# A change to a kernel

A Trainium2 kernel in raw Bass. Each change is traced through the code before it is run; then its result is given, and at the end why.

## The inputs

From the reference program:

~~~python
D_MODEL = 1024
BATCH = 1
SEQ = 256
DEPTH = 1
HEAD_DIM = 64
MIX_WIDTH = D_MODEL
A_HEADS = (MIX_WIDTH // 2) // HEAD_DIM
A_KV_HEADS = 2
B_HEADS = (MIX_WIDTH - A_HEADS * HEAD_DIM) // HEAD_DIM
B_KV_HEADS = 2
A_W = A_HEADS * HEAD_DIM
A_KV_W = A_KV_HEADS * HEAD_DIM
B_W = B_HEADS * HEAD_DIM
B_KV_W = B_KV_HEADS * HEAD_DIM
IN_WIDTH = A_W + 2 * A_KV_W + B_W + 2 * B_KV_W
Q_BLOCK = 128
WINDOW = 128
GRID_W = 64
ROPE_THETA = 10000.0
REL_BUCKETS = 32
REL_MAX_DIST = 128
N_GROUPS = 4
EXPERTS_PER_GROUP = 8
TOP_K = 2
D_EXPERT = D_MODEL // 2
EPS = 1e-6
NEG_INF = -1e30
kernel_name = "hymba_axial_window_hmoe_encoder"
_drawn_inputs = setup_inputs
def setup_inputs(seed: int = 0) -> dict:
    key = jax.random.key(seed)
    ks = jax.random.split(key, 20)
    L, D, F = DEPTH, D_MODEL, D_EXPERT
    G, E = N_GROUPS, EXPERTS_PER_GROUP
    nrm = lambda k, shape, scale: jax.random.normal(k, shape, jnp.float32) * scale
    return {
        "x": nrm(ks[0], (BATCH, SEQ, D), 1.0),
        "norm1_g": 1.0 + nrm(ks[1], (L, D), 0.02),
        "w_in": nrm(ks[2], (L, D, IN_WIDTH), D ** -0.5),
        "qn_g": 1.0 + nrm(ks[3], (L, HEAD_DIM), 0.02),
        "kn_g": 1.0 + nrm(ks[4], (L, HEAD_DIM), 0.02),
        "sink": nrm(ks[5], (L, B_HEADS), 0.5),
        "rel_bias": nrm(ks[6], (REL_BUCKETS, B_HEADS), 0.5),
        "gnorm_a": 1.0 + nrm(ks[7], (L, A_W), 0.02),
        "gnorm_b": 1.0 + nrm(ks[8], (L, B_W), 0.02),
        "w_o": nrm(ks[9], (L, MIX_WIDTH, D), MIX_WIDTH ** -0.5),
        "norm2_g": 1.0 + nrm(ks[10], (L, D), 0.02),
        "w_group": nrm(ks[11], (L, D, G), D ** -0.5),
        "b_group": nrm(ks[12], (L, G), 0.01),
        "w_expert": nrm(ks[13], (L, D, G * E), D ** -0.5),
        "b_expert": nrm(ks[14], (L, G * E), 0.01),
        "w_gate": nrm(ks[15], (L, G, E, D, F), D ** -0.5),
        "w_up": nrm(ks[16], (L, G, E, D, F), D ** -0.5),
        "w_down": nrm(ks[17], (L, G, E, F, D), F ** -0.5),
        "final_g": 1.0 + nrm(ks[18], (D,), 0.02),
    }
def setup_inputs(seed=0):
    import zlib
    import numpy as np
    out = dict(_drawn_inputs(seed))
    spreads = {}
    factors = {'kn_g': 4.1,
     'sink': 8.0,
     'gnorm_a': 9.588,
     'gnorm_b': 10.763,
     'b_group': 26.473,
     'b_expert': 34.55,
     'final_g': 8.332,
     'norm2_g': 4.556}
    for name, (base, spread) in spreads.items():
        noise = np.random.default_rng([zlib.crc32(name.encode()), seed]).standard_normal(out[name].shape)
        drawn = base * np.exp(spread * noise) if base else spread * noise
        out[name] = __import__('jax').numpy.asarray(drawn.astype(out[name].dtype))
    for name, factor in factors.items():
        out[name] = (out[name] * factor).astype(out[name].dtype)
    return out
~~~

## The kernel

This version passes the check below. Parts that the changes do not touch are left out, as marked.

~~~python
from contextlib import ExitStack
import numpy as np
import concourse.bass as bass
from concourse import mybir
F32 = mybir.dt.float32
I32 = mybir.dt.int32
BF16 = mybir.dt.bfloat16
ALU = mybir.AluOpType
ACT = mybir.ActivationFunctionType
AX_X = mybir.AxisListType.X
P = 128
D = 1024
S = 256
TT = S // P
HD = 64
KC = D // P
IN_W = 1536
WINDOW = 128
BUCKETS = 32
GRID_W = 64
GROUPS, PER_GROUP = 4, 8
EXPERTS = GROUPS * PER_GROUP
F = D // 2
FC = F // P
EPS = 1e-6
NEG = -1e30
CAP = 64
PAIRS = EXPERTS // 2
SLOT = 4096
RING = 9
FIRST_FILL = 5
BODY = 3
TRIPS = (PAIRS - 1) // BODY
LAST_DOWN = FIRST_FILL + 6 * (PAIRS - 1) + 4
C_ID, C_UP, C_ONE, C_IOTA = 0, 128, 256, 384
C_COS = C_IOTA + CAP
C_SIN = C_COS + TT * HD
C_ORD = C_SIN + TT * HD
C_ALL = C_ORD + 8
def shape_constants():
    c = np.zeros((P, C_ALL), np.float32)
    c[:, C_ID:C_ID + P] = np.eye(P)
    c[:, C_UP:C_UP + P] = np.triu(np.ones((P, P)), 1)
    c[:, C_ONE:C_ONE + P] = 1.0
    c[:, C_IOTA:C_IOTA + CAP] = np.arange(1, CAP + 1)
    half = HD // 2
    inv = np.float32(10000.0) ** (-np.arange(0, half, 2, dtype=np.float32) / np.float32(half))
    row = np.repeat(np.arange(S // GRID_W), GRID_W).astype(np.float32)[:, None] * inv
    col = np.tile(np.arange(GRID_W), S // GRID_W).astype(np.float32)[:, None] * inv
    ang = np.concatenate([row, row, col, col], -1).reshape(TT, P, HD).transpose(1, 0, 2)
    sign = np.tile(np.repeat(np.array([-1.0, 1.0], np.float32), half // 2), 2)
    c[:, C_COS:C_COS + TT * HD] = np.cos(ang).reshape(P, -1)
    c[:, C_SIN:C_SIN + TT * HD] = (np.sin(ang) * sign).reshape(P, -1)
    c[:, C_ORD:C_ORD + 8] = np.arange(8, 0, -1)
    rel = 2 * P - 1 - np.arange(4 * P)
    n = np.abs(rel)
    nb = BUCKETS // 2
    far = nb // 2 + (np.log(np.maximum(n, 1).astype(np.float32) / np.float32(nb // 2))
                     / np.float32(np.log(WINDOW / (nb // 2))) * np.float32(nb - nb // 2)).astype(np.int32)
    bucket = np.where(rel > 0, nb, 0) + np.where(n < nb // 2, n, np.minimum(far, nb - 1))
    onehot = (np.arange(BUCKETS)[:, None] == bucket[None, :]).astype(np.float32)
    return c, onehot
def bcast(ap, axis, n):
    v = ap.unsqueeze(axis)
    shape = list(v.shape)
    shape[axis] = n
    return v.broadcast_to(shape)
def fill_slot(f):
    return f % RING
def fill_count(f):
    return f // RING + (0 if f % RING < 3 else 1)
def build_encoder(nc, x, norm1_g, w_in, qn_g, kn_g, sink, rel_bias, gnorm_a, gnorm_b, w_o, norm2_g,
                  w_group, b_group, w_expert, b_expert, w_gate, w_up, w_down, final_g, consts, onehot, out):
    bias_line = nc.dram_tensor("bias_line", [8, 4 * P], F32, kind="Internal").ap()
# ... lines 75 to 78 left out
    gate_e = w_gate[0].rearrange("g e (p c) f -> (g e) p (c f)", p=P)
    up_e = w_up[0].rearrange("g e (p c) f -> (g e) p (c f)", p=P)
    down_e = w_down[0].rearrange("g e (c p) d -> (g e) p c d", p=P)
    with ExitStack() as ctx:
        def sb(name, cols, dt=F32, parts=P):
            return ctx.enter_context(nc.sbuf_tensor(name, [parts, cols], dt))
        def sem(name):
            return ctx.enter_context(nc.semaphore(name))
        ring = sb("ring", RING * SLOT)
        h = sb("h", TT * D)[:].rearrange("p (t d) -> p t d", t=TT)
        region_x = sb("region_x", 2048)
# ... lines 90 to 103 left out
        order8 = cst[:, C_ORD:C_ORD + 8]
        slots = [ring[:, s * SLOT:(s + 1) * SLOT] for s in range(RING)]
        w_in_sb = ring[:, 0:KC * IN_W].rearrange("p (c n) -> p c n", c=KC)
        w_o_sb = ring[:, 3 * SLOT:5 * SLOT].rearrange("p (c n) -> p c n", c=KC)
        early = slots[3]
        bias_sb = early[:, 0:3072].rearrange("p (h j) -> p h j", h=8)
        rope_c = early[:, 3072:3328].rearrange("p (a t d) -> p a t d", a=2, t=TT)
# ... lines 111 to 117 left out
        o_junk = g2b[:, 768:1024].bitcast(BF16)
        xT = region_x[:].rearrange("p (c t) -> p c t", c=KC)
        o_sb = region_x[:].rearrange("p (t d) -> p t d", t=TT)
        hTr = region_x[:].rearrange("p (c t) -> p c t", c=KC)
        xgT = region_x[:, 0:1024].rearrange("p (c s) -> p c s", c=KC)
        y_slots = region_x[:, 1024:2048]
        qk = region_q[:].rearrange("p (t b d) -> p t b d", t=TT, b=20)
# ... lines 125 to 131 left out
        qkT = region_t[:].rearrange("p (b t) -> p b t", b=10)
        hn = region_t[:, 0:2048].rearrange("p (t c k) -> p t c k", t=TT, c=KC)
        v_sb = region_v[:].rearrange("p (t h d) -> p t h d", t=TT, h=4)
        probs = region_p[:].rearrange("p (b l k) -> p b l k", b=2, l=4)
# ... lines 136 to 142 left out
        gT = sb("gT", 24)
        router_w = region_t[:, 2048:2048 + KC * 36].rearrange("p (c n) -> p c n", c=KC)
        router_b = sb("router_b", 36)
        sink_b = sb("sink_b", 8)
# ... lines 147 to 161 left out
        sso = stat[:, 192:196].rearrange("p (g t) -> p g t", g=2)
        ro = stat[:, 196:200].rearrange("p (g t) -> p g t", g=2)
        ss2, rstd2 = stat[:, 200:202], stat[:, 202:204]
        ssf, rstdf = stat[:, 204:206], stat[:, 206:208]
        at = [0]
        def scratch(n):
            at[0] += n
            return region_p[:, at[0] - n:at[0]]
        logits = scratch(TT * 36).rearrange("p (t n) -> p t n", t=TT)
        gmax, gsum, gw, top = scratch(TT), scratch(TT), scratch(TT), scratch(TT)
        m1, m2, e2, w1, w2 = (scratch(TT) for _ in range(5))
        g_off = scratch(TT * 4).rearrange("p (t n) -> p t n", t=TT)
        g_exp = scratch(TT * 4).rearrange("p (t n) -> p t n", t=TT)
        g_hot = scratch(TT * 4).rearrange("p (t n) -> p t n", t=TT)
        el_masked = scratch(TT * 32)
        el, first_e, hot1, hot2, w8, eq8 = (scratch(TT * 8).rearrange("p (t n) -> p t n", t=TT) for _ in range(6))
        chosen = scratch(TT * 32).rearrange("p (t e) -> p t e", t=TT)
        over_max = scratch(1)
        ps = [ctx.enter_context(nc.psum_tensor(f"bank{b}", [P, 512], F32)) for b in range(8)]
        GATE, UP, GD0, GD1, TR, PW, SC0, SC1 = range(8)
        consts_in, x_in, small_in, line_stored, bias_in, gain_in = map(sem, ("consts_in", "x_in", "small_in", "line_stored", "bias_in", "gain_in"))
        x1_in, onehot_in, g2_in, final_g_in, router_in, router_w_in = map(sem, ("x1_in", "onehot_in", "g2_in", "final_g_in", "router_in", "router_w_in"))
        w_in_in = [sem(f"w_in_in{c}") for c in range(KC)]
        last_down_in = [sem(f"last_down_in{c}") for c in range(FC)]
        slot_in = [sem(f"slot_in{s}") for s in range(RING)]
        gains_turned, line_ready, line_cut, line_masked = map(sem, ("gains_turned", "line_ready", "line_cut", "line_masked"))
        x_turned, xT_ready, ssx_ready, rstd1_ready = map(sem, ("x_turned", "xT_ready", "ssx_ready", "rstd1_ready"))
        qkv_done, qkv_cut, rope_tables, squared, ssq_ready, rq_ready, roped, k_roped = map(sem, ("qkv_done", "qkv_cut", "rope_tables", "squared", "ssq_ready", "rq_ready", "roped", "k_roped"))
        qk_turned, qkT_ready, scored, max_ready, sink_ready, probs_ready, sink_done = map(sem, ("qk_turned", "qkT_ready", "scored", "max_ready", "sink_ready", "probs_ready", "sink_done"))
        probs_turned, probsT_dve, probsT_act, weighted_v, o_ready = map(sem, ("probs_turned", "probsT_dve", "probsT_act", "weighted_v", "o_ready"))
        sso_ready, ro_ready, mix_turned, mixT_ready, projected, h_added = map(sem, ("sso_ready", "ro_ready", "mix_turned", "mixT_ready", "projected", "h_added"))
        ss2_ready, rstd2_ready, hn_ready, h_turned, hTr_act, hTr_dve, routed, gexp_ready, e2_ready, router_ready = map(
            sem, ("ss2_ready", "rstd2_ready", "hn_ready", "h_turned", "hTr_act", "hTr_dve", "routed", "gexp_ready", "e2_ready", "router_ready"))
        gexp_asked, e2_asked, chosen_ready, ranked, flag_ready = map(sem, ("gexp_asked", "e2_asked", "chosen_ready", "ranked", "flag_ready"))
        k_squared, ssk_ready, hg_ready = map(sem, ("k_squared", "ssk_ready", "hg_ready"))
        dve_chain, pool_chain = sem("dve_chain"), sem("pool_chain")
        pick_ready, gathered, picks_turned, xg_act, xg_dve = map(sem, ("pick_ready", "gathered", "picks_turned", "xg_act", "xg_dve"))
        gate_done, up_done, silu_done, act_done, act_turned, hT_ready = map(sem, ("gate_done", "up_done", "silu_done", "act_done", "act_turned", "hT_ready"))
        down_done, y_ready, place_ready, scattered, sc_free = map(sem, ("down_done", "y_ready", "place_ready", "scattered", "sc_free"))
        ov_turned, ov_nT, ov_free, ov_in, ov_gu, ov_silu, ov_act, ov_act_turned, ov_hT, ov_y, ov_added = map(
            sem, ("ov_turned", "ov_nT", "ov_free", "ov_in", "ov_gu", "ov_silu", "ov_act", "ov_act_turned", "ov_hT", "ov_y", "ov_added"))
        ssf_ready, rstdf_ready, out_ready, stored = map(sem, ("ssf_ready", "rstdf_ready", "out_ready", "stored"))
        KV, QB, QA = range(3)
        STEPS = [(g, jg, qt) for g in (1, 0) for qt in range(TT) for jg in range(2)]
        def landed(eng, f_base, f_const):
            eng.wait_ge(slot_in[fill_slot(f_const)], 16 * fill_count(f_const) + 32 * f_base)
        block = ctx.enter_context(nc.Block())
        @block.sync
        def _(sp):
            sp.dma_start(cst[:], consts).then_inc(consts_in, 16)
            for t, arrived in enumerate((x_in, x1_in)):
                sp.dma_start(h[:, t, :], x_t[t]).then_inc(arrived, 16)
            sp.dma_start(gain_rows[0:8, :], norm1_g.rearrange("l (c p) -> (l c) p", p=P)).then_inc(gain_in, 16)
            sp.dma_start(gain_rows[8:12, :], gnorm_a.rearrange("l (c p) -> (l c) p", p=P)).then_inc(gain_in, 16)
            sp.dma_start(gain_rows[12:16, :], gnorm_b.rearrange("l (c p) -> (l c) p", p=P)).then_inc(gain_in, 16)
            sp.dma_start(gain_rows[16:24, :], norm2_g.rearrange("l (c p) -> (l c) p", p=P)).then_inc(gain_in, 16)
            for c in range(KC):
                if c == 3:
                    sp.wait_ge(line_stored, 16)
# ... lines 221 to 224 left out
            def load(pair, m, fill):
                s = fill_slot(fill)
                src = (gate_e, up_e, down_e)[m // 2]
                e = 2 * pair + m % 2
                if m // 2 == 2:
                    dst = slots[s].rearrange("p (c d) -> p c d", c=FC)
                    one = src[bass.ds(e, 1)].rearrange("a p c d -> (a p) c d")
                else:
                    dst = slots[s]
                    one = src[bass.ds(e, 1)].rearrange("a p n -> (a p) n")
                sp.dma_start(dst, one).then_inc(slot_in[s], 16)
            def wait_used(pair, m):
                back = 6 * pair + m - RING
                prev, what = (pair - 2, m - 3 + 6) if m < 3 else (pair - 1, m - 3)
                done = (gate_done, up_done, down_done)[what // 2]
                sp.wait_ge(done, (prev + 1) * (2 if what // 2 == 2 else 1))
            for pair in range(1 + BODY):
                for m in range(6):
                    fill = FIRST_FILL + 6 * pair + m
                    back = fill - RING
                    if pair == 1 and m == 1:
# ... lines 246 to 254 left out
                    load(pair, m, fill)
                if pair == 1:
                    break
            for pair in range(1, 1 + BODY):
                for m in range(6):
                    fill = FIRST_FILL + 6 * pair + m
                    back = fill - RING
                    if pair == 1 and m == 0:
                        continue
                    if back < FIRST_FILL:
                        sp.wait_ge(projected, 8)
                    else:
                        wait_used(pair, m)
                    load(pair, m, fill)
            def refill(trip, j, matrices):
                for m in matrices:
                    pair = trip * BODY + (1 + j)
                    wait_used(pair, m)
                    load(pair, m, FIRST_FILL + 6 * (1 + j) + m)
            with sp.Fori(1, TRIPS - 1) as trip:
                for j in range(BODY):
                    refill(trip, j, range(6))
            for j in range(BODY - 1):
                refill(TRIPS - 1, j, range(6))
            refill(TRIPS - 1, BODY - 1, range(4))
            wait_used(PAIRS - 1, 4)
            wait_used(PAIRS - 1, 5)
            for c in range(FC):
                for a in range(2):
                    sp.dma_start(slots[fill_slot(LAST_DOWN + a)][:, c * D:(c + 1) * D], down_e[2 * (PAIRS - 1) + a][:, c]).then_inc(last_down_in[c], 16)
            sp.wait_ge(flag_ready, 1)
            over = sp.value_load(over_flag[0:1, 0:1], min_val=0, max_val=1)
            with sp.If(over > 0):
                sp.wait_ge(down_done, 2 * PAIRS)
                with sp.Fori(0, EXPERTS) as e:
                    sp.wait_ge(ov_free, e + 1)
                    sp.dma_start(slots[0], gate_e[bass.ds(e, 1)].rearrange("a p n -> (a p) n")).then_inc(ov_in, 16)
                    sp.dma_start(slots[1], up_e[bass.ds(e, 1)].rearrange("a p n -> (a p) n")).then_inc(ov_in, 16)
                    sp.dma_start(slots[2].rearrange("p (c d) -> p c d", c=FC),
                                 down_e[bass.ds(e, 1)].rearrange("a p c d -> (a p) c d")).then_inc(ov_in, 16)
                sp.wait_ge(ov_in, 48 * EXPERTS)
            for t in range(TT):
                sp.wait_ge(out_ready, t + 1)
                sp.dma_start(out_t[t], final_out[:, t, :]).then_inc(stored, 16)
            sp.wait_ge(stored, 16 * TT)
        @block.gpsimd
        def _(pool):
            n = [0]
            def link(ins):
                n[0] += 1
                ins.then_inc(pool_chain, 1)
                pool.wait_ge(pool_chain, n[0])
            def rstd(dst, src, width, cols, ready):
                link(pool.tensor_scalar(dst, src, 1.0 / width, EPS, ALU.mult, ALU.add))
                pool.tensor_tensor(dst, dst, neg_half[:, 0:cols], ALU.pow).then_inc(ready, 1)
            pool.memset(neg_half, -0.5)
            pool.memset(v_sb[:, :, :, 64], 1.0)
# ... lines 312 to 349 left out
            for t in range(TT):
# ... lines 351 to 355 left out
                rstd(rq[t], ssq[t], HD, 8, rq_ready)
            for k, (g, t) in enumerate(((1, 0), (1, 1), (0, 0), (0, 1))):
                pool.wait_ge(sso_ready, k + 1)
                rstd(ro[:, g, t:t + 1], sso[:, g, t:t + 1], D // 2, 1, ro_ready)
            pool.wait_ge(g2_in, 16)
            pool.wait_ge(scored, 8)
            for t in range(TT):
                pool.wait_ge(ss2_ready, t + 1)
                rstd(rstd2[:, t:t + 1], ss2[:, t:t + 1], D, 1, rstd2_ready)
                pool.tensor_tensor(hn[:, t].rearrange("p c k -> p k c"), h[:, t, :].rearrange("p (k c) -> p k c", c=KC),
                                   g2b[:].rearrange("p (k c) -> p k c", c=KC), ALU.mult).then_inc(hg_ready, 1)
            for t in range(TT):
                pool.wait_ge(ssf_ready, t + 1)
                rstd(rstdf[:, t:t + 1], ssf[:, t:t + 1], D, 1, rstdf_ready)
        @block.scalar
        def _(act):
# ... lines 372 to 390 left out
            act.wait_ge(rstd1_ready, 1)
            def cut(t, n, bank):
                r1, r8 = rstd1[:, t:t + 1], rstd1_8[:, t:t + 1]
                if n == KV:
                    both = ps[bank][:].rearrange("p (g w h d) -> p w g h d", g=2, w=2, h=2)
                    keys = qk[:, t].rearrange("p (g b) d -> p g b d", g=2)[:, :, 8:10, :]
                    vals = v_sb[:, t].rearrange("p (g h) d -> p g h d", g=2)[:, :, :, 0:64]
                    act.activation(keys, both[:, 0], ACT.Copy, scale=r1)
                    last = act.activation(vals, both[:, 1], ACT.Copy, scale=r1)
                else:
                    b0, scale = (10, r8) if n == QB else (0, r1)
                    dst = qk[:, t, b0:b0 + 8, :].rearrange("p (j g) d -> p g j d", g=2)
                    last = act.activation(dst, ps[bank][:].rearrange("p (g j d) -> p g j d", g=2, j=4), ACT.Copy, scale=scale)
                last.then_inc(qkv_cut, 1)
            act.wait_ge(qkv_done, 1)
# ... lines 406 to 427 left out
            def cut_probs(s):
                act.wait_ge(probs_turned, 2 * s + 2)
                if s >= 2:
                    act.wait_ge(weighted_v, s - 1)
                act.activation(probsT[:, s % 2, 1], ps[5][:].rearrange("p (l q) -> p l q", l=4), ACT.Copy).then_inc(probsT_act, 1)
            def square_o(g, t, k):
                act.wait_ge(o_ready, k)
                w = o_sb[:, t, 512 * g:512 * g + 512]
                if (g, t) != (1, 0):
                    act.wait_ge(sso_ready, 2 * (1 - g) + t)
                act.activation(o_junk, w, ACT.Square, accum_out=sso[:, g, t:t + 1]).then_inc(sso_ready, 1)
# ... lines 439 to 462 left out
            act.activation(h_junk, h[:, 0, :], ACT.Square, accum_out=ss2[:, 0:1]).then_inc(ss2_ready, 1)
            for k, (t, b) in enumerate(((0, 0), (0, 1), (1, 0))):
                act.wait_ge(h_turned, k + 1)
                act.activation(hTr[:, 4 * b:4 * b + 4, t * P:(t + 1) * P], ps[4 + 2 * t + b][:].rearrange("p (c t) -> p c t", c=4),
# ... lines 467 to 479 left out
            act.dma_start(final_gb, final_g.partition_broadcast(P)).then_inc(final_g_in, 16)
            def gathered_out(i):
                act.wait_ge(gathered, 2 * i + 1)
                act.activation(xgT[:, 0:4, :], ps[GD0][:].rearrange("p (c s) -> p c s", c=4), ACT.Copy).then_inc(xg_act, 1)
            def silu(i):
                act.wait_ge(gate_done, i + 1)
                if not isinstance(i, int) or i > 0:
                    act.wait_ge(act_done, i)
                act.activation(silu_sb, ps[GATE][:], ACT.Silu).then_inc(silu_done, 1)
            def down_out(i):
                act.wait_ge(scattered, 4 * i + 4)
                for half in range(2):
                    act.wait_ge(down_done, 2 * i + 1 + half)
                    act.activation(y_slots[:, 512 * half:512 * half + 512], ps[GD0 + half][:], ACT.Copy).then_inc(y_ready, 1)
# ... lines 494 to 510 left out
            for t in range(TT):
                act.wait_ge(sc_free, 4 * (PAIRS - 1) + 2 * t + 4)
                act.activation(final_out[:, t, :], h[:, t, :], ACT.Square, accum_out=ssf[:, t:t + 1]).then_inc(ssf_ready, 1)
        @block.vector
        def _(dve):
            n = [0]
            def link(ins):
                n[0] += 1
                ins.then_inc(dve_chain, 1)
                dve.wait_ge(dve_chain, n[0])
# ... lines 521 to 557 left out
            def cut_probs(s):
                dve.wait_ge(probs_turned, 2 * s + 1)
                if s >= 2:
                    dve.wait_ge(weighted_v, s - 1)
                dve.tensor_copy(probsT[:, s % 2, 0], ps[4][:].rearrange("p (l q) -> p l q", l=4)).then_inc(probsT_dve, 1)
            def outputs(s):
# ... lines 564 to 576 left out
                last.then_inc(o_ready, 1)
            def mix_out(g, t, k, bank=7):
                dve.wait_ge(mix_turned, k)
                dve.tensor_tensor(mixT[:, 1 - g, t], ps[bank][:].rearrange("p (c t) -> p c t", c=4),
                                  bcast(gT[:, 8 + 4 * g:12 + 4 * g], 2, P), ALU.mult).then_inc(mixT_ready, 1)
            def add_projection(g, t, half, k, bank):
                dve.wait_ge(projected, k)
                if g == 0:
                    dve.wait_ge(h_added, 4)
                part = h[:, t, 512 * half:512 * half + 512]
                dve.scalar_tensor_tensor(part, ps[bank][:], ro[:, g, t:t + 1], part, ALU.mult, ALU.add).then_inc(h_added, 1)
            def turn_out(k, t):
                dve.wait_ge(qk_turned, k)
                dve.tensor_copy(qkT[:, 0:4, t * P:(t + 1) * P], ps[7][:].rearrange("p (b t) -> p b t", b=4)).then_inc(qkT_ready, 1)
# ... lines 591 to 673 left out
            def first_of(hot, source, value):
                if value is None:
                    link(dve.tensor_scalar(eq8, source, 0.0, None, ALU.is_equal))
                else:
                    link(dve.tensor_tensor(eq8, source, bcast(value, 2, 8), ALU.is_equal))
                link(dve.tensor_tensor(eq8, eq8, bcast(order8, 1, TT), ALU.mult))
                link(dve.tensor_reduce(top, eq8, AX_X, ALU.max))
                link(dve.tensor_tensor(hot, eq8, bcast(top, 2, 8), ALU.is_equal))
# ... lines 682 to 709 left out
            def picks(i):
                r1 = rank1[:, :, bass.ds(2 * i, 2)]
                wt = weight[:, :, bass.ds(2 * i, 2)]
                to = pick.rearrange("p t (a s) -> p t a s", a=2)
                to_w = pick_w.rearrange("p t (a s) -> p t a s", a=2)
                return r1, wt, to, to_w
            def make_picks(i, chain_at):
                r1, wt, to, to_w = picks(i)
                dve.tensor_tensor(to, bcast(bcast(iota1, 1, 2), 1, TT), bcast(r1, 3, CAP), ALU.is_equal).then_inc(dve_chain, 1)
                dve.wait_ge(dve_chain, chain_at)
                dve.tensor_tensor(to_w, to, bcast(wt, 3, CAP), ALU.mult).then_inc(pick_ready, 1)
            def gathered_out(i):
                dve.wait_ge(gathered, 2 * i + 2)
                dve.tensor_copy(xgT[:, 4:8, :], ps[GD1][:].rearrange("p (c s) -> p c s", c=4)).then_inc(xg_dve, 1)
            def hT_out(i):
                dve.wait_ge(act_turned, i + 1)
                dve.tensor_copy(hT, ps[TR][:].rearrange("p (c s) -> p c s", c=FC)).then_inc(hT_ready, 1)
            def product(i):
                dve.wait_ge(silu_done, i + 1)
                dve.wait_ge(up_done, i + 1)
                dve.tensor_tensor(act_sb, silu_sb, ps[UP][:], ALU.mult).then_inc(act_done, 1)
            def add_outputs(i):
                for k in range(4):
                    dve.wait_ge(scattered, 4 * i + k + 5)
                    part = h[:, k // 2, 512 * (k % 2):512 * (k % 2) + 512]
                    dve.tensor_tensor(part, part, ps[SC0 + k % 2][:], ALU.add).then_inc(sc_free, 1)
            def places_out(i):
                dve.wait_ge(picks_turned, i + 1)
                dve.wait_ge(scattered, 4 * i + 4)
                dve.tensor_copy(place_w, ps[PW][:, 0:256]).then_inc(place_ready, 1)
            make_picks(0, n[0] + 1)
            n[0] += 1
            dve.engine_nop().then_inc(sc_free, 2)
            dve.tensor_scalar(weight_over, rank1[:, :, 0:32], float(CAP), None, ALU.is_gt)
            link(dve.tensor_reduce(over_max, ps[1][0:P, 64:96], AX_X, ALU.max))
            dve.tensor_tensor(weight_over, weight_over, weight[:, :, 0:32], ALU.mult)
            dve.tensor_scalar(over_flag[0:1, 0:1], over_max[0:1, :], float(CAP), None, ALU.is_gt).then_inc(flag_ready, 1)
            gathered_out(0)
            dve.wait_ge(picks_turned, 1)
            make_picks(1, n[0] + 1)
            n[0] += 1
            product(0)
            places_out(0)
            base = n[0]
            with dve.Fori(0, TRIPS) as trip:
                for j in range(BODY):
                    i = trip * BODY + (1 + j)
                    gathered_out(i)
                    hT_out(trip * BODY + j)
                    dve.wait_ge(picks_turned, i + 1)
                    make_picks(trip * BODY + (2 + j), trip * BODY + (base + j + 1))
                    product(i)
                    add_outputs(trip * BODY + j)
                    places_out(i)
            n[0] = base + BODY * TRIPS
            hT_out(PAIRS - 1)
            add_outputs(PAIRS - 1)
            over = dve.value_load(over_flag[0:1, 0:1], min_val=0, max_val=1)
            with dve.If(over > 0):
                ov_nT_sb = slots[3].rearrange("p (c t) -> p c t", c=16)
                for t in range(TT):
                    dve.wait_ge(ov_turned, t + 1)
                    for b in range(2):
                        last = dve.tensor_copy(ov_nT_sb[:, 4 * b:4 * b + 4, t * P:(t + 1) * P],
                                               ps[5 + b][:].rearrange("p (c t) -> p c t", c=4))
                    last.then_inc(ov_nT, 1)
                dve.engine_nop().then_inc(ov_free, 1)
                with dve.Fori(0, EXPERTS) as e:
                    for t in range(TT):
                        dve.wait_ge(ov_silu, e * TT + (t + 1))
                        dve.scalar_tensor_tensor(act_sb, silu_sb, weight_over[:, t, bass.ds(e, 1)], ps[1][:],
                                                 ALU.mult, ALU.mult).then_inc(ov_act, 1)
                        dve.wait_ge(ov_act_turned, e * TT + (t + 1))
                        dve.tensor_copy(hT, ps[2][:].rearrange("p (c s) -> p c s", c=FC)).then_inc(ov_hT, 1)
                        dve.wait_ge(ov_y, e * TT + (t + 1))
                        for half in range(2):
                            part = h[:, t, 512 * half:512 * half + 512]
                            last = dve.tensor_tensor(part, part, ps[3 + half][:], ALU.add)
                        last.then_inc(ov_added, 1)
# ... lines 789 to 795 left out
        def _(pe):
# ... lines 797 to 800 left out
            pe.transpose(ps[6][:, 0:24], gain_rows[0:24, :], ident[0:24, 0:24]).then_inc(gains_turned, 1)
            def turn(dst, srcs, done):
                for k, src in enumerate(srcs):
                    last = pe.transpose(dst[:, k * P:k * P + src.shape[0]], src, ident[0:src.shape[0], 0:src.shape[0]])
                last.then_inc(done, 1)
            pe.wait_ge(x_in, 16)
            for b in range(2):
# ... lines 808 to 811 left out
            for b in range(2):
                turn(ps[6 + b], [h[:, 1, c * P:(c + 1) * P] for c in range(4 * b, 4 * b + 4)], x_turned)
            def qkv(t, n, c, bank):
                if n == KV:
                    cols = w_in_sb[:, c, 512:1536].rearrange("p (g w) -> p g w", w=256)[:, 0::3, :]
                else:
                    cols = w_in_sb[:, c, 768:1280] if n == QB else w_in_sb[:, c, 0:512]
                return pe.matmul(ps[bank][:], xT[:, c, t * P:(t + 1) * P], cols, start=(c == 0), stop=(c == KC - 1))
            pe.wait_ge(xT_ready, 4)
            for c in range(KC):
                pe.wait_ge(w_in_in[c], 16)
                qkv(0, KV, c, 0)
                qkv(1, KV, c, 1)
                last = qkv(0, QB, c, 2)
            last.then_inc(qkv_done, 1)
            for c in range(KC):
                last = qkv(1, QB, c, 3)
            last.then_inc(qkv_done, 1)
            def global_q(t, chunks):
                for c in chunks:
                    last = qkv(t, QA, c, 7)
                if c == KC - 1:
                    last.then_inc(qkv_done, 1)
            def pair_cols(t, b):
                return qk[:, t, 2 * b:2 * b + 2, :].rearrange("p a d -> p (a d)")
            def scores(s):
                g, jg, qt = STEPS[s]
# ... lines 839 to 853 left out
            def turn_probs(s):
                pe.wait_ge(probs_ready, s + 1)
                for kt in range(TT):
                    if s >= 1:
                        pe.wait_ge((probsT_dve, probsT_act)[kt], s)
                    for l in range(4):
                        last = pe.transpose(ps[4 + kt][:, l * P:(l + 1) * P], probs[:, s % 2, l, kt * P:(kt + 1) * P], ident)
                    last.then_inc(probs_turned, 1)
            def weigh_v(s):
                g, jg, qt = STEPS[s]
                pe.wait_ge(probsT_dve, s + 1)
                pe.wait_ge(probsT_act, s + 1)
                if s >= 1:
                    pe.wait_ge(o_ready, s)
                for l in range(4):
                    for kt in range(TT):
                        last = pe.matmul(ps[6][:, 65 * l:65 * l + 65], probsT[:, s % 2, kt, l, :],
                                         v_sb[:, kt, 2 * g + l // 2, :], start=(kt == 0), stop=(kt == TT - 1))
                last.then_inc(weighted_v, 1)
            def turn_mix(g, t, bank):
                pe.wait_ge(o_ready, 4 * (1 - g) + 2 * t + 2)
                turn(ps[bank], [o_sb[:, t, 512 * g + c * P:512 * g + (c + 1) * P] for c in range(4)], mix_turned)
            def project(g, t, half, bank):
                for c in range(4 * g, 4 * g + 4):
                    last = pe.matmul(ps[bank][:], mixT[:, 1 - g, t, c - 4 * g, :], w_o_sb[:, c, 512 * half:512 * half + 512],
                                     start=(c == 4 * g), stop=(c == 4 * g + 3))
                last.then_inc(projected, 1)
                return last
            pe.wait_ge(qkv_cut, 3)
            turn(ps[4], [pair_cols(0, b) for b in range(5, 9)], qk_turned)
# ... lines 884 to 938 left out
            def turn_h(t, b):
                pe.wait_ge(h_added, 5 + 2 * t + b)
                turn(ps[4 + 2 * t + b], [h[:, t, c * P:(c + 1) * P] for c in range(4 * b, 4 * b + 4)], h_turned)
            def router_logits(t, chunks):
                for c in chunks:
                    last = pe.matmul(ps[2][:, 36 * t:36 * t + 36], hTr[:, c, t * P:(t + 1) * P], router_w[:, c, :],
                                     start=(c == 0), stop=(c == KC - 1))
                return last
            turn_h(0, 0)
            turn_h(0, 1)
# ... lines 949 to 951 left out
            pe.wait_ge(router_ready, 1)
            router_logits(0, range(KC))
            turn_h(1, 1)
            pe.wait_ge(hTr_act, 3)
# ... lines 956 to 959 left out
            pe.matmul(ps[1][:, 0:32], upper, chosen[:, 0, :], start=True, stop=True)
            pe.matmul(ps[1][:, 32:64], upper, chosen[:, 1, :], start=True, stop=False)
            pe.matmul(ps[1][:, 32:64], ones, chosen[:, 0, :], start=False, stop=True)
            pe.matmul(ps[1][:, 64:96], ones, chosen[:, 0, :], start=True, stop=False)
            pe.matmul(ps[1][:, 64:96], ones, chosen[:, 1, :], start=False, stop=True).then_inc(ranked, 1)
            def gather(i):
                pe.wait_ge(pick_ready, i + 1)
                for b in range(2):
                    for c in range(4):
                        for t in range(TT):
                            last = pe.matmul(ps[GD0 + b][:, c * P:(c + 1) * P], hn[:, t, 4 * b + c, :], pick[:, t, :],
                                             start=(t == 0), stop=(t == TT - 1))
                    last.then_inc(gathered, 1)
                if not isinstance(i, int) or i > 0:
                    pe.wait_ge(place_ready, i)
                for t in range(TT):
                    last = pe.transpose(ps[PW][:, t * P:(t + 1) * P], pick_w[:, t, :], ident)
                last.then_inc(picks_turned, 1)
            def up_or_gate(bank, slot_a, slot_b):
                for c in range(KC):
                    for a, s in enumerate((slot_a, slot_b)):
                        last = pe.matmul(ps[bank][64 * a:64 * a + 64, :], xgT[:, c, 64 * a:64 * a + 64],
                                         slots[s][:, c * F:(c + 1) * F], start=(c == 0), stop=(c == KC - 1))
                return last
            def gates_and_ups(i, trip, f):
                pe.wait_ge(xg_act, i + 1)
                pe.wait_ge(xg_dve, i + 1)
                for k, (bank, done) in enumerate(((GATE, gate_done), (UP, up_done))):
                    landed(pe, trip, f + 2 * k)
                    landed(pe, trip, f + 2 * k + 1)
                    last = up_or_gate(bank, fill_slot(f + 2 * k), fill_slot(f + 2 * k + 1))
                    last.then_inc(done, 1)
            def turn_act(i):
                pe.wait_ge(act_done, i + 1)
                for c in range(FC):
                    last = pe.transpose(ps[TR][:, c * P:(c + 1) * P], act_sb[:, c * P:(c + 1) * P], ident)
                last.then_inc(act_turned, 1)
            def down(i, trip, f):
                pe.wait_ge(hT_ready, i + 1)
                landed(pe, trip, f + 4)
                landed(pe, trip, f + 5)
                for half in range(2):
                    for c in range(FC):
                        for a in range(2):
                            w = slots[fill_slot(f + 4 + a)]
                            last = pe.matmul(ps[GD0 + half][64 * a:64 * a + 64, :], hT[:, c, 64 * a:64 * a + 64],
                                             w[:, c * D + 512 * half:c * D + 512 * half + 512],
                                             start=(c == 0), stop=(c == FC - 1))
                    last.then_inc(down_done, 1)
            def scatter(i):
                pe.wait_ge(y_ready, 2 * i + 2)
                pe.wait_ge(place_ready, i + 1)
                for k in range(4):
                    pe.wait_ge(sc_free, 4 * i + k + 1)
                    last = pe.matmul(ps[SC0 + k % 2][:], place_w[:, (k // 2) * P:(k // 2 + 1) * P],
                                     y_slots[:, 512 * (k % 2):512 * (k % 2) + 512], start=True, stop=True)
                    last.then_inc(scattered, 1)
                return last
            pe.wait_ge(hn_ready, 2)
            gather(0)
            gates_and_ups(0, 0, FIRST_FILL)
            pe.nop().then_inc(scattered, 4)
            with pe.Fori(0, TRIPS) as trip:
                for j in range(BODY):
                    i = trip * BODY + (1 + j)
                    before = trip * BODY + j
                    f = FIRST_FILL + 6 * (1 + j)
                    gather(i)
                    turn_act(before)
                    pe.wait_ge(xg_act, i + 1)
                    pe.wait_ge(xg_dve, i + 1)
                    down(before, trip, f - 6)
                    gates_and_ups(i, trip, f)
                    scatter(before)
            turn_act(PAIRS - 1)
            pe.wait_ge(hT_ready, PAIRS)
            for c in range(FC):
                pe.wait_ge(last_down_in[c], 32)
                for half in range(2):
                    for a in range(2):
                        last = pe.matmul(ps[GD0 + half][64 * a:64 * a + 64, :], hT[:, c, 64 * a:64 * a + 64],
                                         slots[fill_slot(LAST_DOWN + a)][:, c * D + 512 * half:c * D + 512 * half + 512],
                                         start=(c == 0), stop=(c == FC - 1))
                    if c == FC - 1:
                        last.then_inc(down_done, 1)
            scatter(PAIRS - 1)
            pe.wait_ge(flag_ready, 1)
            over = pe.value_load(over_flag[0:1, 0:1], min_val=0, max_val=1)
            with pe.If(over > 0):
                ov_nT_sb = slots[3].rearrange("p (c t) -> p c t", c=16)
                for t in range(TT):
                    if t:
                        pe.wait_ge(ov_nT, t)
                    else:
                        pe.wait_ge(sc_free, 4 * PAIRS + 2)
                    for b in range(2):
                        for c in range(4):
                            last = pe.transpose(ps[5 + b][:, c * P:(c + 1) * P], hn[:, t, 4 * b + c, :], ident)
                    last.then_inc(ov_turned, 1)
                pe.wait_ge(ov_nT, TT)
                with pe.Fori(0, EXPERTS) as e:
                    pe.wait_ge(ov_in, e * 48 + 48)
                    for t in range(TT):
                        for bank in range(2):
                            for c in range(KC):
                                last = pe.matmul(ps[bank][:], ov_nT_sb[:, c, t * P:(t + 1) * P],
                                                 slots[bank][:, c * F:(c + 1) * F], start=(c == 0), stop=(c == KC - 1))
                        last.then_inc(ov_gu, 1)
                        pe.wait_ge(ov_act, e * TT + (t + 1))
# ... lines 1069 to 1072 left out
                        for half in range(2):
                            for c in range(FC):
                                last = pe.matmul(ps[3 + half][:], hT[:, c, :],
                                                 slots[2][:, c * D + 512 * half:c * D + 512 * half + 512],
                                                 start=(c == 0), stop=(c == FC - 1))
                        last.then_inc(ov_y, 1)
# ... lines 1079 to 1081 left out
_INS = ["x", "norm1_g", "w_in", "qn_g", "kn_g", "sink", "rel_bias", "gnorm_a", "gnorm_b", "w_o", "norm2_g",
        "w_group", "b_group", "w_expert", "b_expert", "w_gate", "w_up", "w_down", "final_g"]
def kernel(**inputs):
    import numpy as _np
    import concourse.bacc as _bacc
    from concourse import mybir as _mybir
    from concourse.bass_utils import run_bass_kernel_spmd as _run
    nc = _bacc.Bacc("TRN2", target_bir_lowering=False, num_devices=1)
    arrays, args = {}, []
    consts, onehot = shape_constants()
    every = [(n, inputs[n]) for n in _INS] + [("consts", consts), ("onehot", onehot)]
    for name, value in every:
        a = _np.ascontiguousarray(value)
        arrays[f"in_{name}_dram"] = a
        args.append(nc.dram_tensor(f"in_{name}_dram", a.shape, _mybir.dt.from_np(a.dtype), kind="ExternalInput").ap())
    out = nc.dram_tensor("out_dram", (1, S, D), F32, kind="ExternalOutput").ap()
    build_encoder(nc, *args, out)
    r = _run(nc, [arrays], core_ids=[0])
    return r.results[0]["out_dram"]
~~~

## The check

Each version is built for the chip and then run in the instruction-level simulator with its race detector on. The run must end, and the outputs must be finite and agree with the reference within bounds. A version can fail by a data race, a semaphore race, a deadlock, NaN or inf, wrong values, a read of memory that it has not written, or a refusal by the build. The simulator fills memory that was never written with NaN and refuses most reads of bytes that still belong to an earlier tile.

## Change 1, to the kernel above

~~~diff
--- before.py
+++ after.py
@@ -31,6 +31,8 @@
 FIRST_FILL = 5
 BODY = 3
 TRIPS = (PAIRS - 1) // BODY
+LAST_UP = FIRST_FILL + 6 * (PAIRS - 1) + 2
+LAST_PIECES = 4
 LAST_DOWN = FIRST_FILL + 6 * (PAIRS - 1) + 4
 C_ID, C_UP, C_ONE, C_IOTA = 0, 128, 256, 384
 C_COS = C_IOTA + CAP
@@ -183,6 +185,7 @@
         x1_in, onehot_in, g2_in, final_g_in, router_in, router_w_in = map(sem, ("x1_in", "onehot_in", "g2_in", "final_g_in", "router_in", "router_w_in"))
         w_in_in = [sem(f"w_in_in{c}") for c in range(KC)]
         last_down_in = [sem(f"last_down_in{c}") for c in range(FC)]
+        last_up_in = [sem(f"last_up_in{c}") for c in range(LAST_PIECES)]
         slot_in = [sem(f"slot_in{s}") for s in range(RING)]
         gains_turned, line_ready, line_cut, line_masked = map(sem, ("gains_turned", "line_ready", "line_cut", "line_masked"))
         x_turned, xT_ready, ssx_ready, rstd1_ready = map(sem, ("x_turned", "xT_ready", "ssx_ready", "rstd1_ready"))
@@ -276,7 +279,13 @@
                     refill(trip, j, range(6))
             for j in range(BODY - 1):
                 refill(TRIPS - 1, j, range(6))
-            refill(TRIPS - 1, BODY - 1, range(4))
+            refill(TRIPS - 1, BODY - 1, range(2))
+            wait_used(PAIRS - 1, 2)
+            wait_used(PAIRS - 1, 3)
+            for c in range(LAST_PIECES):
+                cols = slice(c * SLOT // LAST_PIECES, (c + 1) * SLOT // LAST_PIECES)
+                for a in range(2):
+                    sp.dma_start(slots[fill_slot(LAST_UP + a)][:, cols], up_e[2 * (PAIRS - 1) + a][:, cols]).then_inc(last_up_in[c], 16)
             wait_used(PAIRS - 1, 4)
             wait_used(PAIRS - 1, 5)
             for c in range(FC):
@@ -981,14 +990,12 @@
                         last = pe.matmul(ps[bank][64 * a:64 * a + 64, :], xgT[:, c, 64 * a:64 * a + 64],
                                          slots[s][:, c * F:(c + 1) * F], start=(c == 0), stop=(c == KC - 1))
                 return last
-            def gates_and_ups(i, trip, f):
+            def products(i, trip, f, bank, done):
                 pe.wait_ge(xg_act, i + 1)
                 pe.wait_ge(xg_dve, i + 1)
-                for k, (bank, done) in enumerate(((GATE, gate_done), (UP, up_done))):
-                    landed(pe, trip, f + 2 * k)
-                    landed(pe, trip, f + 2 * k + 1)
-                    last = up_or_gate(bank, fill_slot(f + 2 * k), fill_slot(f + 2 * k + 1))
-                    last.then_inc(done, 1)
+                landed(pe, trip, f)
+                landed(pe, trip, f + 1)
+                up_or_gate(bank, fill_slot(f), fill_slot(f + 1)).then_inc(done, 1)
             def turn_act(i):
                 pe.wait_ge(act_done, i + 1)
                 for c in range(FC):
@@ -1017,20 +1024,37 @@
                 return last
             pe.wait_ge(hn_ready, 2)
             gather(0)
-            gates_and_ups(0, 0, FIRST_FILL)
+            products(0, 0, FIRST_FILL, GATE, gate_done)
+            products(0, 0, FIRST_FILL + 2, UP, up_done)
             pe.nop().then_inc(scattered, 4)
-            with pe.Fori(0, TRIPS) as trip:
+            def pair_step(trip, j):
+                i = trip * BODY + (1 + j)
+                before = trip * BODY + j
+                f = FIRST_FILL + 6 * (1 + j)
+                gather(i)
+                turn_act(before)
+                pe.wait_ge(xg_act, i + 1)
+                pe.wait_ge(xg_dve, i + 1)
+                down(before, trip, f - 6)
+                products(i, trip, f, GATE, gate_done)
+                return i, before, f
+            with pe.Fori(0, TRIPS - 1) as trip:
                 for j in range(BODY):
-                    i = trip * BODY + (1 + j)
-                    before = trip * BODY + j
-                    f = FIRST_FILL + 6 * (1 + j)
-                    gather(i)
-                    turn_act(before)
-                    pe.wait_ge(xg_act, i + 1)
-                    pe.wait_ge(xg_dve, i + 1)
-                    down(before, trip, f - 6)
-                    gates_and_ups(i, trip, f)
+                    i, before, f = pair_step(trip, j)
+                    products(i, trip, f + 2, UP, up_done)
                     scatter(before)
+            for j in range(BODY):
+                i, before, f = pair_step(TRIPS - 1, j)
+                if j < BODY - 1:
+                    products(i, TRIPS - 1, f + 2, UP, up_done)
+                    scatter(before)
+            scatter(PAIRS - 2)
+            for c in range(KC):
+                pe.wait_ge(last_up_in[c * LAST_PIECES // KC], 32)
+                for a in range(2):
+                    last = pe.matmul(ps[UP][64 * a:64 * a + 64, :], xgT[:, c, 64 * a:64 * a + 64],
+                                     slots[fill_slot(LAST_UP + a)][:, c * F:(c + 1) * F], start=(c == 0), stop=(c == KC - 1))
+            last.then_inc(up_done, 1)
             turn_act(PAIRS - 1)
             pe.wait_ge(hT_ready, PAIRS)
             for c in range(FC):
~~~

### Trace

1. The hunks in order.
 - Constants: `LAST_UP = FIRST_FILL + 6 * (PAIRS - 1) + 2` and `LAST_PIECES = 4` are added.
 - Semaphores: four are added, `last_up_in[0..3]`.
 - Sync queue: the last `refill` is cut from `range(4)` to `range(2)`. Matrices 2 and 3 of pair 15 (the two up matrices) now arrive in four column pieces per slot, counted on `last_up_in`.
 - PE helper: `gates_and_ups` becomes `products`, one bank per call.
 - PE main part: the loop runs `TRIPS - 1` trips and the last trip is unrolled. In the final pair, `scatter(PAIRS - 2)` is issued before the final up matmuls, which write bank `UP` and read the ring piece by piece.

2. Constants. PAIRS = 16, TRIPS = 15 // 3 = 5, FIRST_FILL = 5. LAST_UP = 5 + 90 + 2 = 97, so the slots are 97 % 9 = 7 and 98 % 9 = 8. LAST_DOWN = 99, giving slots 0 and 1. The four fills do not overlap one another. The printed semaphore declarations come to about 118, and four more stay below the 256 hardware semaphores that the Trainium skill states for a NeuronCore, of which some are reserved.

3. Are slots 7 and 8 free when the pieces are written? `wait_used(15, 2)` has m < 3, so prev = 13 and what = 5, and it waits `down_done >= 28`. The previous fill of slot 7 is 88 = 5 + 6·13 + 5, matrix 5 of pair 13, whose reads end with `down_done` 28. `wait_used(15, 3)` has prev = 14 and what = 0, and waits `gate_done >= 15`. Slot 8 previously held fill 89, matrix 0 of pair 14, consumed at `gate_done` 15. Both old contents are used before the new DMAs are issued.

4. Are the pieces complete at the PE reads? SLOT // 4 = 1024 columns per piece, and chunk c covers columns 512c to 512c + 511, so chunks 0,1 fall in piece 0 and chunks 6,7 in piece 3. `c * LAST_PIECES // KC` gives 0,0,1,1,2,2,3,3, which matches. Each piece has two DMAs of 16, and `pe.wait_ge(last_up_in[...], 32)` needs the full count of both. The Trainium skill's DMA page says that only the full increment means all data landed, and 32 is the full sum. `up_e[30 + a][:, cols]` is a [128, 1024] source for a [128, 1024] destination. Nothing is open here.

5. `products` for ordinary pairs. For pair 0, `f = 5` and `f = 7` cover fills 5,6 and 7,8, the same as k = 0 and 1 of the removed helper. In the dynamic loop `products(i, trip, f + 2, UP, up_done)` gives the same fills and the same waits. The repeated `xg_act` and `xg_dve` waits are already met. In the unrolled trip `trip` is the integer 4, so `32 * f_base` = 128 and the counts carry on from trip 3. For the last gate, f = 23 with trip 4: fill_count(23) = 3, slot 5, target 48 + 128 = 176. Fill 95 is slot 5's eleventh counted fill from fill 5 onward (5, 14, ..., 95), so 11·16 = 176. That agrees, since `range(2)` still loads it.

6. Loop coverage. Trips 0 to 3 handle i = 1..12. The unrolled trip handles i = 13, 14 and 15 with before = 12, 13 and 14. For j = 0 and 1 the order stays: up products, then `scatter(before)`. For j = 2 the order is `pair_step(4, 2)`, then `scatter(14)`, then the up matmuls of pair 15. In the old order `gates_and_ups(15)` preceded `scatter(14)`. The question is whether anything that `scatter(14)` waits for depends on `up_done` reaching 16.

7. The waits in `scatter(14)`, first the two outer ones. `y_ready >= 30` comes from `down_out(14)` on the scalar engine, which waits for `scattered >= 60` and `down_done` 29 and 30. `scattered` after scatter(13) is 4 (from the nop) + 56 = 60, and `down(14)` was issued in `pair_step`. The scalar loop order (lines 494 to 510) is left out. `silu(15)`, if ahead of it, needs `gate_done` 16 and `act_done` 15, and both come earlier. `place_ready >= 15` comes from `places_out(14)`, at the end of the vector engine's i = 14 iteration. That iteration needs `up_done` 15 and scatter(13), both already issued. These two waits can be met.

8. The inner wait is `pe.wait_ge(sc_free, 4 * i + k + 1)`. For i = 14 it asks for 57, 58, 59, 60 at k = 0..3. `sc_free` starts with `dve.engine_nop().then_inc(sc_free, 2)`, and each `add_outputs` adds 4. After add_outputs(13) the value is 2 + 4·14 = 58. So k = 0 and k = 1 pass and write SC0 and SC1, and `scattered` becomes 61 and 62. At k = 2 the PE needs 59, which only the first add of `add_outputs(14)` can give, because the banks alternate as `ps[SC0 + k % 2]`.

9. Where does `add_outputs(14)` stand on the vector engine? The DVE loop is unchanged. For trip 4, j = 2, i = 15 it runs `gathered_out(15)`, `hT_out(14)`, the wait on `picks_turned`, `make_picks(16, ...)`, `product(15)`, `add_outputs(14)`, `places_out(15)`. `product(15)` holds `dve.wait_ge(up_done, i + 1)`, that is `up_done >= 16`. The vector queue is strict FIFO by the Trainium skill, and the wait sits in program order, so the add of bank SC0 is not reached until `up_done` is 16.

10. Who raises `up_done` to 16? Pair 0 gives 1, trips 0 to 3 give 12 more (13), and i = 13 and 14 give 14 and 15. The sixteenth is `last.then_inc(up_done, 1)` after the final up matmuls, placed behind `scatter(PAIRS - 2)` on the PE stream. The PE is at `wait_ge(sc_free, 59)` inside that scatter. By the Trainium skill, TensorE's reorder window only pulls LDWEIGHTS ahead of in-flight matmuls, while matmuls start in program order, so the up matmuls cannot overtake.

11. Could another increment break the cycle? The printed `sc_free` increments on the way are the nop and `add_outputs`. In the overflow path the PE waits for `sc_free` 4·16 + 2 = 66 = 2 + 64, which fits these being all of them. `up_done` is raised only in `products` and by the final matmul. The old code escaped because its up matmuls for pair 15 preceded the scatter: the DVE passed `product(15)` and drained SC0 while the scatter ran. For i = 13 and 14 that order survives, so nothing stops sooner.

12. Remaining places. xgT of pair 15 is not rewritten before the late reads, as no `gather(16)` exists. Bank UP was last read by product(14), which `turn_act(14)` on `act_done` 15 precedes. Neither yields an earlier fault.

13. Weighing. The cycle is certain on every schedule: the PE waits for `sc_free` 59, the DVE waits for `up_done` 16, and each increment lies behind the other's wait. The DMA pieces, slots and counts are sound, and no race or illegal operand is met first. The forecast is a hang in the last pair, after two of the four scatter matmuls of pair 14.

Verdict before the run: it deadlocks (chance of passing: 3 in 100).

### Result

The version deadlocked.

~~~text
DeadlockException: Deadlock detected!
simulate(): machine quiescent with 45 timeline(s) still parked — deadlock:
  core 0 I-1112: parked on SemWait { wait: SyncWait { sync_type: semaphore, id: 197, ant_name: Some("up_done"), wait_mode: sem_ge_reg, wait_value: None, wait_reg: Some("DVE_tmp_1094") }, receive_overhead_ns: 7 }
  core 0 I-2326: parked on SemWait { wait: SyncWait { sync_type: semaphore, id: 206, ant_name: Some("sc_free"), wait_mode: sem_ge_imm, wait_value: Some(59), wait_reg: None }, receive_overhead_ns: 29 }
[cut]
~~~

## Trying a fix

Steps 8 to 10 found this fault: `sc_free` 59 is the PE's wait at k = 2 of `scatter(PAIRS - 2)`, and `up_done` is `product(15)`'s register wait. The repair must put the final up matmuls before k = 2; k = 0 and 1 may stay ahead. The message is cut.

~~~diff
--- before.py
+++ after.py
@@ -1014,8 +1014,8 @@
                                              start=(c == 0), stop=(c == FC - 1))
                     last.then_inc(down_done, 1)
-            def scatter(i):
+            def scatter(i, ks=range(4)):
                 pe.wait_ge(y_ready, 2 * i + 2)
                 pe.wait_ge(place_ready, i + 1)
-                for k in range(4):
+                for k in ks:
                     pe.wait_ge(sc_free, 4 * i + k + 1)
                     last = pe.matmul(ps[SC0 + k % 2][:], place_w[:, (k // 2) * P:(k // 2 + 1) * P],
@@ -1049,5 +1049,5 @@
                     products(i, TRIPS - 1, f + 2, UP, up_done)
                     scatter(before)
-            scatter(PAIRS - 2)
+            scatter(PAIRS - 2, range(2))
             for c in range(KC):
                 pe.wait_ge(last_up_in[c * LAST_PIECES // KC], 32)
@@ -1056,4 +1056,5 @@
                                      slots[fill_slot(LAST_UP + a)][:, c * F:(c + 1) * F], start=(c == 0), stop=(c == KC - 1))
             last.then_inc(up_done, 1)
+            scatter(PAIRS - 2, range(2, 4))
             turn_act(PAIRS - 1)
             pe.wait_ge(hT_ready, PAIRS)
~~~

The PE passes `sc_free` 57 and 58, raises `up_done` to 16, and then waits for 59 and 60, which `add_outputs(14)` supplies after `product(15)`. The four increments of `scattered` keep their order and total. The repeated `y_ready` and `place_ready` waits are already met, and neither count rises before the second half. The late piece reads of slots 7 and 8 have not yet run and are the remaining risk; their counts and ranges agree. Chance of passing: 93 in 100.

The patched version passed the check.

The run confirms that the cycle is gone and that the piecewise up loads give right values in the simulator; the patched version was not run on a chip. The patch cures the fault with no extra order. It gives up half of the early scatter: k = 2 and 3 now follow the final up matmuls. "The repair must put the final up matmuls before k = 2" is too strong: by the printed code the DVE could instead run `add_outputs(14)` before `product(15)`.

## Why change 1 failed

The deciding rule comes from the code: on each queue a wait sits in program order before the increment that the other queue needs. Before the change, `gates_and_ups(15)` preceded `scatter(14)`, so the same DVE order did no harm. A chip would hang too, since the Trainium skill gives VectorE a strict FIFO and starts matmuls in program order (not run).

The trace in hindsight. The verdict before the run was right, and steps 8 to 10 decided it. Step 12 words one order backwards: `turn_act(14)` does not precede `product(14)`, it waits for `act_done` 15, which `product(14)` raises, so the read of bank `UP` is over before the late up matmuls. The recounts agree: 118 printed semaphores, target 176 for the last gate's slot 5, and `scattered` 60 before `scatter(14)`. Step 7's claim that the two outer waits can be met rested partly on the scalar loop, which is left out; the parked wait on 59 settles it, because the PE had passed both. The patched version keeps the column pieces and their counts and passes, which supports steps 3 and 4 in the simulator.

To carry over. When a change moves a handshaked step ahead of a producer on one engine, walk the consumer engine's program order too, and check with the counter's running value that the increment each wait needs is not behind a wait on that producer.
